# A change to a kernel

A Trainium2 kernel in raw Bass. Each change is traced through the code before it is run; then its result is given, and at the end why.

## The inputs

From the reference program:

~~~python
D_MODEL = 1024
BATCH = 1
SEQ = 512
DEPTH = 2
HEAD_DIM = 64
ROPE_THETA = 500000.0
ROPE_FRAC = 4
EPS = 1e-6
Q_BLOCK = 128
A_WIDTH = D_MODEL // 2
A_GROUPS = 4
A_GDIM = A_WIDTH // A_GROUPS
A_CHUNK = 128
B_HEADS = 8
B_QK_DIM = 32
B_V_DIM = 2 * B_QK_DIM
B_WIDTH = B_HEADS * B_V_DIM
C_WIDTH = D_MODEL // 2
C_KERNEL = 31
D_HEADS = 8
D_KV_GROUPS = 2
D_WIDTH = D_HEADS * HEAD_DIM
CMP_BLOCK = 32
CMP_STRIDE = 16
CMP_HIDDEN = 2 * HEAD_DIM
SLC_BLOCK = 64
SLC_TOPK = 16
WINDOW = 512
MEM_TOKENS = 256
M_HEADS = 4
M_WIDTH = M_HEADS * HEAD_DIM
MIX_WIDTH = A_WIDTH + B_WIDTH + M_WIDTH
EVEN_SPLITS = (A_WIDTH, A_WIDTH, A_WIDTH,
               2 * B_HEADS * B_QK_DIM, 2 * B_HEADS * B_QK_DIM, B_WIDTH, B_WIDTH,
               M_WIDTH, M_WIDTH)
ODD_SPLITS = (C_WIDTH, C_WIDTH, C_WIDTH,
              D_WIDTH, 6 * D_KV_GROUPS * HEAD_DIM, 3 * D_HEADS, D_WIDTH,
              M_WIDTH, M_WIDTH)
EVEN_IN = sum(EVEN_SPLITS)
ODD_IN = sum(ODD_SPLITS)
DEPTH_2 = 1
def setup_inputs(seed=0):
    out = dict(first_inputs(seed))
    for name, value in second_inputs(seed + 1).items():
        if name != "x":
            out[name + "_2"] = value
    return out
def setup_inputs(seed=0):
    import zlib
    import numpy as np
    out = dict(_drawn_inputs(seed))
    spreads = {}
    factors = {'mem_norm': 8.0,
     'l0_a_vnorm': 5.561,
     'l0_b_qnorm': 2.946,
     'l0_b_knorm': 2.867,
     'l0_b_lk1': 3.547,
     'l0_b_lq2': 8.0,
     'l0_b_subln': 3.591,
     'l0_m_qnorm': 8.0,
     'l0_m_knorm': 8.0,
     'l1_c_conv_b': 4.697,
     'l1_c_norm': 3.549,
     'l1_d_qnorm': 8.0,
     'l1_d_knorm': 8.0,
     'l1_d_cmp_pos_k': 8.0,
     'l1_d_cmp_pos_v': 8.0,
     'l1_m_qnorm': 8.0,
     'l1_m_knorm': 8.0,
     'ctx_2': 2.706,
     'ada_b_2': 2.668,
     'norm1_g_2': 5.609,
     'norm2_g_2': 3.759,
     'dn_norm_g_2': 7.281,
     'q_a_norm_g_2': 8.0,
     'kv_a_norm_g_2': 8.0,
     'q_norm_g_2': 8.0,
     'k_norm_g_2': 8.0}
    for name, (base, spread) in spreads.items():
        noise = np.random.default_rng([zlib.crc32(name.encode()), seed]).standard_normal(out[name].shape)
        drawn = base * np.exp(spread * noise) if base else spread * noise
        out[name] = jnp.asarray(drawn.astype(out[name].dtype))
    for name, factor in factors.items():
        out[name] = (out[name] * factor).astype(out[name].dtype)
    return out
~~~

## The kernel

This version passes the check below. Parts that the changes do not touch are left out, as marked.

~~~python
from contextlib import ExitStack
import math
import numpy as np
import concourse.bass as bass
from concourse import mybir
F32 = mybir.dt.float32
ALU = mybir.AluOpType
ACT = mybir.ActivationFunctionType
AX_X = mybir.AxisListType.X
P = 128
D = 1024
KD = D // P
# ... lines 13 to 24 left out
        self.sem = sem
# ... lines 26 to 30 left out
        self.sem = sem
# ... lines 32 to 36 left out
class Kit:
# ... lines 38 to 42 left out
        self.ps = stack.enter_context(nc.psum_tensor("banks", [P, 8, 512], F32))
# ... lines 44 to 54 left out
        sem = self.sem(name)
# ... lines 56 to 63 left out
    def part(self, name, tiles=1):
        const, at, n = self.place[name]
        c = const[:, at:at + n]
        return c if tiles == 1 else c.rearrange("p (t n) -> p t n", t=tiles)
# ... lines 68 to 80 left out
        before = self.goal[i - SLOTS] if i >= SLOTS else 0
# ... lines 82 to 103 left out
class ExpertStream:
    ROOM = 2 * 1408
    def __init__(self, kit, ring, early, a):
        self.kit = kit
        flat = ring[:, :, :].rearrange("p s n -> p (s n)")
        self.rooms = [early[:, i, :] for i in range(early.shape[1])]
        self.rooms += [flat[:, i * self.ROOM:(i + 1) * self.ROOM] for i in range(4)]
        self.slots = 0
# ... lines 112 to 161 left out
def columns(n0, n1, step=512):
    return [(a, min(step, n1 - a)) for a in range(n0, n1, step)]
def project(kit, stream, matrix, units, engines=2, ahead=SLOTS):
# ... lines 165 to 171 left out
    flat = [u for _, us in work for u in us]
# ... lines 173 to 213 left out
    def __init__(self, kit, stream, work, banks, follows=None):
        self.kit, self.stream, self.banks, self.follows = kit, stream, banks, follows
        self.groups, self.first, u = [], [], 0
        for matrix, units in work:
# ... lines 218 to 223 left out
        self.flat = [x for _, _, us, _ in self.groups for x in us]
# ... lines 225 to 234 left out
    def tensor(self, pe, before=None, halves=None, behind=None):
        kit = self.kit
        for i, first, us, nk in self.groups:
# ... lines 238 to 270 left out
        self.kit, self.stream, self.groups = kit, stream, matrix.groups
# ... lines 272 to 277 left out
        self.turned = kit.counter("ada_turned", 1)
# ... lines 279 to 283 left out
        kit = self.kit
# ... lines 285 to 299 left out
        kit, nc = self.kit, self.kit.nc
# ... lines 301 to 325 left out
        kit = self.kit
# ... lines 327 to 344 left out
def norm_and_turn(kit, src, tiles, dst, gain, shift=None, rows=None, sync=None, landed=None, roots=None):
# ... lines 346 to 358 left out
        turned = kit.counter("turned", T * ng)
# ... lines 360 to 422 left out
    turned = kit.counter("turned", G)
    taken = [kit.counter("taken_dve", (G + 1) // 2), kit.counter("taken_act", G // 2)]
    def bank(g):
        srcs, dst = groups[g]
# ... lines 427 to 454 left out
        sums = kit.sb(st, "prob_sums", [P, 4, 2])
        inv = kit.sb(st, "inverse_sums", [P, 4, 2])
# ... lines 457 to 461 left out
        turned = kit.counter("probs_turned", U)
# ... lines 463 to 553 left out
                        step(dve, nc.vector.tensor_tensor(s[:, 0, :], s[:, 0, :], x["mask"][0], ALU.add))
# ... lines 555 to 562 left out
                        step(dve, nc.vector.tensor_tensor(p[:, 0, :], p[:, 0, :], x["mask"][1], ALU.mult))
# ... lines 564 to 594 left out
def attend_twins(kit, units, groups, compressed=None, room=None, out_room=None):
# ... lines 596 to 601 left out
        sums = kit.sb(st, "prob_sums", [P, G, 2, 8])
# ... lines 603 to 607 left out
        turned = kit.counter("probs_turned", U)
# ... lines 609 to 715 left out
        elementwise(kit, vector=vector, scalar=scalar, gpsimd=gpsimd, tensor=tensor)
def attend_joined(kit, units, finishes):
    nc = kit.nc
    U = len(units)
    with ExitStack() as st:
# ... lines 721 to 723 left out
        sums = kit.sb(st, "prob_sums", [P, 4, 2])
        inv = kit.sb(st, "inverse_sums", [P, 4, 2])
# ... lines 726 to 732 left out
        turned = kit.counter("probs_turned", U)
# ... lines 734 to 842 left out
        def gpsimd(pool):
            for u in range(U):
# ... lines 845 to 847 left out
                nc.gpsimd.tensor_tensor(diagonal[:, u % 3, :, :], kit.ident.unsqueeze(1).broadcast_to([P, 2, P]),
                                        weights[:, u % 4, :].unsqueeze(2).broadcast_to([P, 2, P]), ALU.mult).then_inc(weighted.sem, 1)
        elementwise(kit, vector=vector, scalar=scalar, gpsimd=gpsimd, tensor=tensor)
class CompressedBranch:
    def __init__(self, kit, st, qT, kcT, values, gates, out):
        self.kit, self.qT, self.kcT, self.values, self.gates, self.out = kit, qT, kcT, values, gates, out
# ... lines 854 to 860 left out
        self.turned = kit.counter("compressed_turned", TX)
# ... lines 862 to 867 left out
        kit, nc = self.kit, self.kit.nc
# ... lines 869 to 887 left out
    def vector(self, dve):
        kit, nc = self.kit, self.kit.nc
        step = kit.dve_step
# ... lines 891 to 895 left out
        def shift(t):
# ... lines 897 to 901 left out
            nc.vector.tensor_tensor(self.seen(t), self.seen(t), bc(s), ALU.subtract).then_inc(self.shifted.sem, 1)
# ... lines 903 to 916 left out
    def scalar(self, act):
        kit, nc = self.kit, self.kit.nc
# ... lines 919 to 921 left out
        for t in range(TX):
            act.wait_ge(self.turned.sem, self.turned(t + 1))
            nc.scalar.activation(self.pT[:, t, :, :], kit.ps[:, 2 * t:2 * t + 2, 0:P], ACT.Copy).then_inc(self.kept.sem, 1)
        for t in range(TX):
            act.wait_ge(self.summed.sem, self.summed(t + 1))
            nc.scalar.activation(self.out[:, t, :], kit.ps[:, 4 + t, :], ACT.Copy).then_inc(self.parked.sem, 1)
def mean_squares(kit, dve, sq, ms, parts):
    nc = kit.nc
    at = 0
    for src, _, _ in parts:
# ... lines 932 to 937 left out
    return kit.nc.scalar.activation(ms, ms, ACT.Sqrt, bias=kit.eps[0:ms.shape[0], :])
# ... lines 939 to 942 left out
    at = 0
    for src, dst, _ in parts:
        n, G, d = src.shape
        ins = nc.vector.tensor_tensor(dst, src, ms[0:n, at:at + G].unsqueeze(2).broadcast_to([n, G, d]), ALU.mult)
        at += G
    kit.dve_step(dve, ins)
    for src, dst, gain in parts:
        n, G, d = src.shape
        g = gain if len(gain.shape) == 3 else gain.unsqueeze(1).broadcast_to([n, G, d])
        ins = nc.vector.tensor_tensor(dst, dst, g, ALU.mult)
# ... lines 953 to 955 left out
    step = kit.dve_step
# ... lines 957 to 974 left out
CHUNK = 64
# ... lines 976 to 981 left out
    row, col = i[:, None], i[None, :]
# ... lines 983 to 1001 left out
def second_constant_parts():
    i = np.arange(P)
    row, col = i[:, None], i[None, :]
    same = (row // CHUNK) == (col // CHUNK)
    parts = {}
    for d, before in (("f", col < row), ("b", col > row)):
# ... lines 1008 to 1015 left out
    while s < CHUNK:
        pair = (row // (2 * s)) == (col // (2 * s))
        level = (pair & (row % (2 * s) >= s) & (col % (2 * s) < s)) * 1.0
# ... lines 1019 to 1030 left out
    at, place = 0, {}
# ... lines 1032 to 1094 left out
def elementwise(kit, vector=None, scalar=None, gpsimd=None, tensor=None, sync=None):
# ... lines 1096 to 1111 left out
def project_mix(kit, stream, matrix, x, mix, mixT, early, roots, vector, scalar):
# ... lines 1113 to 1118 left out
    turned = kit.counter("turned", NK)
# ... lines 1120 to 1123 left out
    sums = kit.counter("row_sums", TX)
    with ExitStack() as st:
# ... lines 1126 to 1163 left out
        def act_program(act):
            def keep(i):
                act.wait_ge(turned.sem, turned(i + 1))
                nc.scalar.activation(mixT[:, ks[i], :].rearrange("p (t n) -> p t n", t=TX), bank(i), ACT.Copy).then_inc(kept.sem, 1)
# ... lines 1168 to 1190 left out
        elementwise(kit, vector=dve_program, scalar=act_program, tensor=tensor, sync=sync)
def opening(kit, stream, a, const, x, memT, hT, g_in, pairs, modulation, spare):
    nc = kit.nc
    step = kit.dve_step
# ... lines 1195 to 1209 left out
        sums = kit.counter("row_sums", R)
        rooted = kit.counter("roots_ready", 2)
        scaled = kit.counter("rows_scaled", R)
        turned = kit.counter("turned", 2 * R)
# ... lines 1214 to 1300 left out
        elementwise(kit, vector=vector, scalar=scalar, tensor=tensor, sync=sync)
    return loaded
def first_layer(kit, stream, m, a, const, x, memT, cols, rows_park, row_roots):
    nc = kit.nc
    step = kit.dve_step
    with ExitStack() as st:
# ... lines 1307 to 1332 left out
        with ExitStack() as hs:
# ... lines 1334 to 1350 left out
            heads = lambda v, d: v.rearrange("p (h d) -> p h d", d=d)
# ... lines 1352 to 1399 left out
            def tensor(pe):
# ... lines 1401 to 1416 left out
                def mix(pe):
                    pe.wait_ge(masked.sem, masked(1))
# ... lines 1419 to 1424 left out
            masked = kit.counter("spatial_masked", 1)
# ... lines 1426 to 1442 left out
            def vector(dve):
# ... lines 1444 to 1471 left out
                nc.vector.tensor_tensor(wsT[:, :, :], wsT[:, :, :], kit.part("upper").unsqueeze(1).broadcast_to([P, 4, P]), ALU.mult).then_inc(masked.sem, 1)
# ... lines 1473 to 1516 left out
def second_rows(kit, st, stream, m, hT, memT, at):
    nc = kit.nc
    step = kit.dve_step
    tb, conv_a, conv_y, raw, mem_kv, yc, vc, cw, cwT, cb, posT, w2, dqk, mqk, PAD = (
        at[n] for n in ("tb", "conv_a", "conv_y", "raw", "mem_kv", "yc", "vc", "cw", "cwT", "cb", "posT", "w2", "dqk", "mqk", "PAD"))
# ... lines 1522 to 1535 left out
    sums = kit.counter("mean_squares_ready", 2)
    roots = kit.counter("roots_ready", 2)
    rows_ready = kit.counter("rows_scaled", 1)
    heads = lambda v: v.rearrange("p (h d) -> p h d", d=64)
# ... lines 1540 to 1555 left out
    def units(n0, nn):
# ... lines 1557 to 1561 left out
        off = n0 - (1024 if n0 < 2048 else 1280)
# ... lines 1563 to 1580 left out
    for dst, n0, nf in ((at["qT"], DQ, 4), (at["mqT"], MQ, 2)):
# ... lines 1582 to 1591 left out
    turned = kit.counter("turned", len(turns))
# ... lines 1593 to 1634 left out
    def scalar(act):
# ... lines 1636 to 1641 left out
        for u in range(flow.total):
# ... lines 1643 to 1648 left out
            if u == last:
                for i in range(1, len(turns), 2):
                    act.wait_ge(turned.sem, turned(i + 1))
                    nc.scalar.activation(turns[i][1], turn_bank(i), ACT.Copy).then_inc(turns_taken[1].sem, 1)
# ... lines 1653 to 1706 left out
    elementwise(kit, vector=vector, scalar=scalar, tensor=tensor, sync=sync)
def second_layer(kit, stream, m, a, x, memT, row_roots):
    nc = kit.nc
    step = kit.dve_step
# ... lines 1711 to 1809 left out
TA = TC + TX
# ... lines 1811 to 1844 left out
    step = kit.dve_step
# ... lines 1846 to 1875 left out
def second_opening(kit, a, x, const, hT, cwT, gx, g12, cols, scratch, parks, row_roots):
    nc = kit.nc
    step = kit.dve_step
    R = TX + TC
    NT = 3 * HEADS
    flat = scratch[:, :, :].rearrange("p c n -> p (c n)")
# ... lines 1882 to 1895 left out
        sums = kit.counter("row_sums", TC)
        rooted = kit.counter("roots_ready", 1)
        scaled = kit.counter("rows_scaled", R)
        turned = kit.counter("turned", 2 * R + NT // 4)
# ... lines 1900 to 1984 left out
        elementwise(kit, vector=vector, scalar=scalar, tensor=tensor, sync=sync)
    return parked
def project_and_convolve(kit, stream, matrix, hT, qk, raw_v, small, cwT, parked, pairs):
    nc = kit.nc
    step = kit.dve_step
# ... lines 1990 to 1995 left out
    with ExitStack() as st:
# ... lines 1997 to 2066 left out
        def scalar(act):
# ... lines 2068 to 2079 left out
            for c in range(NT):
# ... lines 2081 to 2084 left out
                for part, (seg, n) in enumerate(((SEG_C, CTX), (SEG_X, SEQ))):
                    u = 2 * c + part
                    act.wait_ge(products.sem, products(u + 1))
                    nc.scalar.activation(tile(c)[:, seg:seg + n], kit.ps[:, bank(u), 0:n], ACT.Copy).then_inc(taken.sem, 1)
            silu(NT - 1)
            for s in range(0, n_small, 2):
                act.wait_ge(products.sem, products(2 * NT + s + 1))
                dst, src = small_part(s)
                nc.scalar.activation(dst, src, ACT.Copy).then_inc(taken.sem, 1)
# ... lines 2094 to 2130 left out
        elementwise(kit, vector=vector, scalar=scalar, tensor=tensor, sync=sync)
class DeltaChain:
    def __init__(self, kit, hg, space, batches):
        self.hg = hg
        self.heads = slice(4 * hg, 4 * hg + 4)
        rooms = []
        def room(n):
            at = sum(rooms)
            rooms.append(4 * n)
            return space[:, at:at + 4 * n].rearrange("p (h n) -> p h n", h=4)
# ... lines 2141 to 2147 stand in the diff
        X = len([b for b in batches if b[1] >= TC])
# ... lines 2149 to 2155 stand in the diff
        self.scores_summed, self.scores_ready, self.queries_landed, self.queries_ready = (
            sig("scores_summed", X), sig("scores_ready", X), sig("queries_landed", 16 * X), sig("queries_ready", X))
        self.rows_summed, self.residual_ready, self.v_new_ready, self.state_ready = sig("rows_summed", 3 * N - 2), sig("residual_ready", N), sig("v_new_ready", N), sig("state_ready", N)
# ... lines 2159 to 2167 stand in the diff
    H = HEADS
    HALVES = (slice(0, CHUNK), slice(CHUNK, P))
    W = 2 * TA * H
    def at(t):
        return SEG_C + t * P if t < TC else SEG_X + (t - TC) * P
    with ExitStack() as st:
        sb = lambda name, shape: kit.sb(st, name, shape)
# ... lines 2175 to 2178 left out
        beta = sb("beta", [P, 2, TA, H])
# ... lines 2180 to 2213 left out
        def turn_v(pe, i):
            if i >= 4:
                act = i - 4 in by_act
                pe.wait_ge(v_taken[act].sem, v_taken[act]((by_act if act else by_dve).index(i - 4) + 1))
# ... lines 2218 to 2224 left out
        def flat(v):
            return v[:, :, :, :].rearrange("p r t h -> p (r t h)")
        def vector(dve):
# ... lines 2228 to 2251 left out
            for r in range(2):
                first, later = HALVES if r == 0 else HALVES[::-1]
# ... lines 2254 to 2263 left out
        def scalar(act):
            astep = kit.act_step
            astep(act, nc.scalar.activation(beta[:, 0, :, :], ab[:, :, 16:24], ACT.Sigmoid))
            nc.scalar.activation(beta[:, 1, :, :], ab[:, :, 24:32], ACT.Sigmoid).then_inc(given.sem, 1)
# ... lines 2268 to 2274 left out
            nc.scalar.activation(flat(eg), flat(cum), ACT.Exp).then_inc(given.sem, 1)
            nc.scalar.activation(flat(egl), flat(rest), ACT.Exp)
            nc.scalar.activation(flat(chunk_decay), flat(chunk_decay), ACT.Exp).then_inc(given.sem, 1)
            for i in by_act[3:]:
                take_v(act, i)
        def tensor(pe):
# ... lines 2281 to 2285 left out
            nc.tensor.matmul(kit.ps[:, 1, 0:W], kit.part("same"), flat(g), start=True, stop=True)
            nc.tensor.matmul(kit.ps[:, 1, W:2 * W], kit.part("other"), flat(g), start=True, stop=True)
            pe.wait_ge(given.sem, given(1))
            nc.tensor.matmul(kit.ps[:, 0, W:2 * W], kit.part("swap_pairs"), flat(beta), start=True, stop=True).then_inc(summed.sem, 1)
# ... lines 2290 to 2293 left out
            nc.tensor.transpose(kit.ps[0:W, 2, P:2 * P], flat(eg), kit.ident).then_inc(summed.sem, 1)
            for i in range(17, G):
                turn_v(pe, i)
        elementwise(kit, vector=vector, scalar=scalar, tensor=tensor, sync=sync)
        batches = []
# ... lines 2299 to 2301 left out
        N = len(batches)
        LEVELS = [2, 4, 8, 16, 32]
        chains = [DeltaChain(kit, hg, spaces[hg], batches) for hg in range(2)]
# ... lines 2305 to 2313 left out
        def in_order(r):
            return HALVES if r == 0 else HALVES[::-1]
# ... lines 2316 to 2318 left out
        def per_row(c, v, b, n):
            r, t = batches[b]
            return v[:, r, t, c.heads].unsqueeze(2).broadcast_to([P, 4, n])
        def key_tile(c, b, h, part=slice(0, P)):
            t = batches[b][1]
            return qk[:, 8 + 4 * c.hg + h, at(t) + part.start:at(t) + part.stop]
        def sync_loads(sp):
            sp.wait_ge(parked.sem, parked(32))
            for b, (r, t) in enumerate(batches):
                w = (r * TA + t) * H
                for c in chains:
                    if b:
                        sp.wait_ge(c.solver_ready.sem, c.solver_ready(b))
# ... lines 2332 to 2334 left out
                    sp.dma_start(c.decay.rearrange("p h n -> p (h n)"), row_bc(src)).then_inc(c.rows_landed.sem, 16)
                for c in chains:
                    if with_out(b):
                        if outs(b):
                            sp.wait_ge(c.out_summed.sem, c.out_summed(outs(b)))
                        src = rows_park[1, w + 4 * c.hg:w + 4 * c.hg + 4, :].rearrange("h n -> (h n)")
                        sp.dma_start(c.queries.rearrange("p h n -> p (h n)"), row_bc(src)).then_inc(c.queries_landed.sem, 16)
        def tensor_steps(pe):
            def keys(c, b):
# ... lines 2344 to 2393 stand in the diff
                    return
                n = outs(b)
                if n:
                    r = 0 if n <= TX else 1
                    pe.wait_ge(c.out_taken[r].sem, c.out_taken[r](n - r * TX))
                for h in range(4):
# ... lines 2400 to 2409 left out
            def solve(c, s):
                pe.wait_ge(c.residual_ready.sem, c.residual_ready(s + 1))
                pe.wait_ge(c.solver_ready.sem, c.solver_ready(s + 1))
                for h in range(4):
                    ins = nc.tensor.matmul(c.full(3)[:, h, :], c.solver[:, h, :], c.values[:, h, :], start=True, stop=True)
                ins.then_inc(c.rows_summed.sem, 1)
# ... lines 2416 to 2433 left out
            left, right = chains
            for it in range(N + 1):
                if it == N:
                    for piece in (scores, seen, solve, output):
                        for c in chains:
                            piece(c, it - 1)
                    continue
                stating = it > 0
                for c in chains:
                    keys(c, it)
                if stating:
# ... lines 2445 to 2474 stand in the diff
                    pool.wait_ge(c.turned_ready.sem, c.turned_ready(7 * b - 5))
                d = "bf"[batches[b][0]]
                nc.gpsimd.tensor_tensor(c.base_mask, over_heads(f"level_{d}1"), per_row(c, pair_beta, b, CHUNK), ALU.mult).then_inc(c.base_ready.sem, 1)
            def mask(c, b, i):
                if i >= 2:
                    pool.wait_ge(c.z_summed.sem, c.z_summed(6 * b + i - 1))
                else:
                    pool.wait_ge(c.turned_ready.sem, c.turned_ready(7 * b + 1))
                d = "fb"[batches[b][0]]
                nc.gpsimd.tensor_tensor(c.odd if i % 2 else c.even, c.matrix, over_heads(f"level_{d}{LEVELS[i]}"), ALU.mult).then_inc(c.masked.sem, 1)
            def shift(c, b):
# ... lines 2486 to 2488 left out
                decay = c.decay.rearrange("p h (a n) -> p h a n", a=2)
                kit.pool_step(pool, nc.gpsimd.tensor_tensor(decay, decay, by_half, ALU.subtract))
                nc.gpsimd.tensor_tensor(c.decay, c.decay, over_heads("unseen_" + "fb"[r]), ALU.subtract).then_inc(c.shifted.sem, 1)
            def values(c, b):
# ... lines 2493 to 2496 left out
                nc.gpsimd.tensor_tensor(c.values, v, per_row(c, beta, b, P), ALU.mult).then_inc(c.values_ready.sem, 1)
            def rest_keys(c, b):
# ... lines 2499 to 2504 left out
                nc.gpsimd.tensor_tensor(c.keys_rest, k, per_row(c, egl, b, P), ALU.mult).then_inc(c.rest_ready.sem, 1)
            def queries(c, b):
# ... lines 2507 to 2510 left out
                nc.gpsimd.tensor_tensor(c.queries, c.queries, qk[:, c.heads, at(t):at(t) + P], ALU.mult).then_inc(c.queries_ready.sem, 1)
# ... lines 2512 to 2532 left out
        def scalar_steps(act):
            def off(c, b):
                r, t = batches[b]
                first, later = in_order(r)
                act.wait_ge(c.keys_summed.sem, c.keys_summed(b + 1))
                for h in range(4):
                    ins = nc.scalar.activation(c.matrix_off[later, h, :], c.low(3)[later, h, :], ACT.Identity, scale=beta[later, r, t, 4 * c.hg + h:4 * c.hg + h + 1], bias=0.0)
                ins.then_inc(c.off_ready.sem, 1)
            def level(c, b, i):
# ... lines 2542 to 2555 stand in the diff
            def new_values(c, s):
                act.wait_ge(c.rows_summed.sem, c.rows_summed(row_products(s) + 2))
                nc.scalar.activation(c.v_new, c.full(3), ACT.Copy).then_inc(c.v_new_ready.sem, 1)
            def output(c, s):
                r, t = batches[s]
                if t < TC or r:
                    return
                act.wait_ge(c.out_summed.sem, c.out_summed(outs(s) + 1))
                dst = o[:, t - TC, 512 * c.hg:512 * c.hg + 512].rearrange("p (h n) -> p h n", h=4)
                nc.scalar.activation(dst, c.full(2), ACT.Copy).then_inc(c.out_taken[0].sem, 1)
            for it in range(N + 1):
                inverting, stating = it < N, it > 0
                if inverting:
# ... lines 2569 to 2581 stand in the diff
                    if stating and i == 4:
                        for c in chains:
                            output(c, it - 1)
                if inverting:
                    for c in chains:
                        off_level(c, it)
# ... lines 2588 to 2609 stand in the diff
                    dve.wait_ge(c.rows_summed.sem, c.rows_summed(row_products(b - 1) + 2))
                if b in (0, TA):
                    nc.vector.memset(c.solver[later, :, first], 0.0)
                dve.wait_ge(c.turned_ready.sem, c.turned_ready(7 * b + 7))
                dve.wait_ge(c.decay_ready.sem, c.decay_ready(b + 1))
                for o_rows in HALVES:
# ... lines 2616 to 2623 stand in the diff
                dve.wait_ge(c.scores_summed.sem, c.scores_summed(outs(b) + 1))
                nc.vector.tensor_tensor(c.scores, c.full(2), c.decay, ALU.mult).then_inc(c.scores_ready.sem, 1)
            def residual(c, s):
                r, t = batches[s]
                dve.wait_ge(c.rows_summed.sem, c.rows_summed(row_products(s) + 1))
                dve.wait_ge(c.values_ready.sem, c.values_ready(s + 1))
                for h in range(4):
# ... lines 2631 to 2654 left out
            for it in range(N + 1):
                inverting, stating = it < N, it > 0
                if inverting:
                    for c in chains:
                        matrix(c, it)
                if stating:
                    for c in chains:
# ... lines 2662 to 2673 stand in the diff
                    for c in chains:
                        output(c, it - 1)
                if inverting:
                    for c in chains:
                        solver_own(c, it)
                    for c in chains:
                        solver_off(c, it)
        elementwise(kit, tensor=tensor_steps, gpsimd=gpsimd_steps, scalar=scalar_steps, vector=vector_steps, sync=sync_loads)
def second_half(kit, stream, m, a, x, out, place, parked, cols):
    nc = kit.nc
    step = kit.dve_step
    x_park, h_park, s_park, y_park, rows_park = parked
    heads = lambda v, d: v.rearrange("p (h d) -> p h d", d=d)
# ... lines 2687 to 2698 left out
def mix_branches(kit, stream, m, a, x, parked, g2, cols, rows, normed, early, weights, router):
    nc = kit.nc
    step = kit.dve_step
# ... lines 2702 to 2704 left out
    with ExitStack() as st:
# ... lines 2706 to 2715 left out
        turned = kit.counter("turned", JOBS + 2 * TX)
# ... lines 2717 to 2823 left out
        def keep(eng, side, j):
            eng.wait_ge(turned.sem, turned(j + 1))
            if side:
                nc.scalar.activation(job(j)[1], bank(j), ACT.Copy).then_inc(kept[1].sem, 1)
# ... lines 2828 to 2887 left out
        elementwise(kit, vector=vector, scalar=scalar, tensor=tensor, sync=sync)
def rope_axes(kit, dve, tmp, v, cos, sin):
    nc = kit.nc
    step = kit.dve_step
# ... lines 2892 to 2903 left out
def latent_attention(kit, stream, m, a, x, s_park, h_park, y_park, more):
    nc = kit.nc
    step = kit.dve_step
    heads = lambda v, d: v.rearrange("p (h d) -> p h d", d=d)
    with ExitStack() as st:
# ... lines 2909 to 2924 left out
        with ExitStack() as es:
# ... lines 2926 to 2942 left out
            inverse = kit.counter("sums_emptied", 3)
# ... lines 2944 to 3012 left out
            def vector(dve):
# ... lines 3014 to 3046 left out
                def complete_keys(g):
                    flow.wait_taken(dve, first_kv + TA * (g + 1))
                    part = mk[:, :, 2 * g:2 * g + 2]
                    step(dve, nc.vector.tensor_tensor(part, part, msr.unsqueeze(2).broadcast_to([P, TA, 2]), ALU.add))
                    dve.sem_inc(sums.sem, 1)
                def invert_keys(g):
                    dve.wait_ge(roots.sem, roots(4 + g))
                    part = mk[:, :, 2 * g:2 * g + 2]
                    ins = nc.vector.reciprocal(part, part)
                    if g < 3:
                        ins.then_inc(inverse.sem, 1)
# ... lines 3058 to 3085 left out
            def gpsimd(pool):
                for g in range(3):
                    pool.wait_ge(inverse.sem, inverse(g + 1))
# ... lines 3089 to 3091 left out
def latent_heads(kit, q, kv, kr, key_scale, x):
# ... lines 3093 to 3096 left out
    with ExitStack() as st:
# ... lines 3098 to 3105 left out
        sums = kit.sb(st, "prob_sums", [P, 8])
        inv = kit.sb(st, "inverse_sums", [P, 8])
# ... lines 3108 to 3113 left out
        turned = kit.counter("probs_turned", U)
# ... lines 3115 to 3192 left out
        def keep_head(eng, side, h, j):
# ... lines 3194 to 3197 left out
            if side:
                nc.scalar.activation(dst, job_bank(h, j), ACT.Copy).then_inc(head_kept[1].sem, 1)
            else:
                nc.vector.tensor_copy(dst, job_bank(h, j)).then_inc(head_kept[0].sem, 1)
        def keep_probs(eng, side, u):
# ... lines 3203 to 3205 left out
            if side:
                nc.scalar.activation(probs_turned[:, u % 2, 1, :], kit.ps[:, 5, 0:HALF], ACT.Copy).then_inc(kept[1].sem, 1)
# ... lines 3208 to 3254 left out
        elementwise(kit, vector=vector, scalar=scalar, gpsimd=gpsimd, tensor=tensor)
def experts(kit, a, x, g2, shift2, rows, normed, weights, out):
    nc = kit.nc
    step = kit.dve_step
    E = N_EXPERTS
    SLOTS_ALL = E * CAP
    with ExitStack() as st:
# ... lines 3262 to 3440 left out
        def scalar(act):
            keep_chosen(act, 0, 0)
            for p in range(pairs):
# ... lines 3444 to 3446 left out
                for g, (f0, f1) in enumerate(blocks):
                    act.wait_ge(hid_turned.sem, hid_turned(3 * p + g + 1))
                    nc.scalar.activation(hidT[:, f0:f1, :].rearrange("p f n -> p (f n)"), kit.ps[:, g, 0:(f1 - f0) * P], ACT.Copy).then_inc(hid_kept.sem, 1)
# ... lines 3450 to 3480 left out
        elementwise(kit, vector=vector, scalar=scalar, gpsimd=gpsimd, tensor=tensor, sync=sync)
# ... lines 3482 to 3491 left out
        kit = Kit(nc, stack)
# ... lines 3493 to 3529 left out
~~~

## The check

Each version is built for the chip and then run in the instruction-level simulator with its race detector on. The run must end, and the outputs must be finite and agree with the reference within bounds. A version can fail by a data race, a semaphore race, a deadlock, NaN or inf, wrong values, a read of memory that it has not written, or a refusal by the build. The simulator fills memory that was never written with NaN and refuses most reads of bytes that still belong to an earlier tile. The race detector takes semaphore waits and drains, with what follows from them, as order. Queue order serves between TensorE's matmuls and transposes, except in the row-tile case below; on another engine it does not order a compute instruction's write after an earlier compute instruction's read, whatever the distance. It also counts as data races, when nothing orders them, two engines on one PSUM bank and 32-partition quadrant, reads included; two matmuls from different row tiles of one tiling mode into one bank and quadrant; and two Pool instructions in which different Q7 cores both read or both write the same 16 partitions, the cores being counted from each operand's start partition. A wait on an engine's compute instruction covers its earlier compute instructions. Most reads of SBUF or PSUM bytes last written under another tensor's name are refused, padding included.

## Change 1, to the kernel above

~~~diff
--- before.py
+++ after.py
@@ -2141,7 +2141,7 @@
         self.matrix, self.matrix_off, self.even, self.odd, self.base_mask = (room(CHUNK) for _ in range(5))
         self.turned, self.z, self.inverse = (room(CHUNK) for _ in range(3))
         at = sum(rooms) - 8 * CHUNK
-        self.z_and_inverse = space[:, at:at + 8 * CHUNK]
+        self.z_and_inverse = space[:, at:at + 8 * CHUNK].rearrange("p (j h n) -> p h j n", j=2, h=4)
         self.decay, self.solver, self.scores, self.keys_rest = (room(P) for _ in range(4))
         self.values, self.v_new, self.queries, self.state = (room(P) for _ in range(4))
         N = len(batches)
@@ -2149,7 +2149,8 @@
         sig = lambda n, c: kit.counter(f"{n}_{hg}", c)
         self.keys_summed, self.base_ready, self.off_ready, self.solver_ready = (sig(n, N) for n in ("keys_summed", "base_ready", "off_ready", "solver_ready"))
         self.masked, self.dt_summed = sig("masked", 5 * N), sig("dt_summed", 5 * N)
-        self.z_summed, self.z_ready, self.d_summed = (sig(n, 6 * N) for n in ("z_summed", "z_ready", "d_summed"))
+        self.d_summed = sig("d_summed", 7 * N)
+        self.z_summed, self.z_ready = (sig(n, 6 * N) for n in ("z_summed", "z_ready"))
         self.turned_ready, self.inverse_ready = sig("turned_ready", 7 * N), sig("inverse_ready", 5 * N)
         self.rows_landed, self.shifted, self.decay_ready = sig("rows_landed", 16 * N), sig("shifted", N), sig("decay_ready", N)
         self.values_ready, self.rest_ready = sig("values_ready", N), sig("rest_ready", N - 2)
@@ -2159,9 +2160,13 @@
         self.out_summed = sig("out_summed", X)
         self.out_taken = [sig("out_taken_act", X // 2), sig("out_taken_dve", X // 2)]
         self.full = lambda b: kit.ps[:, 4 * hg + b, :].rearrange("p (h n) -> p h n", h=4)
-        self.flat = lambda b: kit.ps[:, 4 * hg + b, :]
         self.low = lambda b: kit.ps[:, 4 * hg + b, 0:256].rearrange("p (h n) -> p h n", h=4)
-        self.high = lambda b: kit.ps[:, 4 * hg + b, 256:512].rearrange("p (h n) -> p h n", h=4)
+        two = kit.ps[:, 4 * hg:4 * hg + 2, :].rearrange("p b n -> p (b n)")
+        slots = two[:, 0:768].rearrange("p (h s) -> p h s", h=4)
+        self.level_sums, self.base_sums = slots[:, :, 0:CHUNK], slots[:, :, CHUNK:2 * CHUNK]
+        self.level_and_base = slots[:, :, 0:2 * CHUNK].rearrange("p h (j n) -> p h j n", j=2)
+        self.inverse_sums = two[:, 768:1024].rearrange("p (h n) -> p h n", h=4)
+        self.keys_sums = two[:, 0:384].rearrange("p (a s) -> p a s", a=2)[:, :, CHUNK:3 * CHUNK].rearrange("p a (b n) -> p a b n", b=2)
 def delta_net(kit, qk, v_tok, v_groups, small, s_park, al, dt, scratch, o):
     nc = kit.nc
     step = kit.dve_step
@@ -2344,50 +2349,78 @@
                 first, later = in_order(batches[b][0])
                 for h in range(4):
                     for o_rows in HALVES:
-                        nc.tensor.matmul(c.high(0)[o_rows, h, :], key_tile(c, b, h, o_rows), key_tile(c, b, h, o_rows), start=True, stop=True, tile_position=(0, o_rows.start))
+                        nc.tensor.matmul(c.keys_sums[o_rows, h // 2, h % 2, :], key_tile(c, b, h, o_rows), key_tile(c, b, h, o_rows), start=True, stop=True, tile_position=(0, o_rows.start))
                 if b:
                     pe.wait_ge(c.state_ready.sem, c.state_ready(b))
                 for h in range(4):
                     ins = nc.tensor.matmul(c.low(3)[later, h, :], key_tile(c, b, h, later), key_tile(c, b, h, first), start=True, stop=True, tile_position=(0, later.start))
                 ins.then_inc(c.keys_summed.sem, 1)
-            def level(c, b, i):
-                n = 5 * b + i
-                pe.wait_ge(c.masked.sem, c.masked(n + 1))
+            def beside(h, o_rows):
+                return o_rows if h == 3 else HALVES[1 - HALVES.index(o_rows)]
+            def level_begin(c, b, i):
+                pe.wait_ge(c.masked.sem, c.masked(5 * b + i + 1))
                 pe.wait_ge(c.turned_ready.sem, c.turned_ready(7 * b + 2 + i))
+                if i:
+                    pe.wait_ge(c.inverse_ready.sem, c.inverse_ready(5 * b + i))
+                elif b:
+                    pe.wait_ge(c.solver_ready.sem, c.solver_ready(b))
+            def level_head(c, b, i, h):
                 mask = c.odd if i % 2 else c.even
-                for h in range(4):
-                    for o_rows, other in (HALVES, HALVES[::-1]):
-                        ins = nc.tensor.matmul(c.low(0)[other, h, :], mask[o_rows, h, :], c.turned[o_rows, h, :], start=True, stop=True, tile_position=(o_rows.start, other.start))
-                        if i == 0:
-                            ins = nc.tensor.matmul(c.high(0)[other, h, :], c.turned[o_rows, h, :], kit.part("ident_half")[o_rows], start=True, stop=True, tile_position=(o_rows.start, other.start))
-                ins.then_inc(c.z_summed.sem, 1)
-            def update(c, b, i):
+                for o_rows in HALVES:
+                    p = beside(h, o_rows)
+                    ins = nc.tensor.matmul(c.level_sums[p, h, :], mask[o_rows, h, :], c.turned[o_rows, h, :], start=True, stop=True, tile_position=(o_rows.start, p.start))
+                    if i == 0:
+                        ins = nc.tensor.matmul(c.base_sums[p, h, :], c.turned[o_rows, h, :], kit.part("ident_half")[o_rows], start=True, stop=True, tile_position=(o_rows.start, p.start))
+                if h == 3:
+                    ins.then_inc(c.z_summed.sem, 1)
+            def update_begin(c, b, i):
                 pe.wait_ge(c.z_ready.sem, c.z_ready(6 * b + i + 1))
                 if i:
                     pe.wait_ge(c.inverse_ready.sem, c.inverse_ready(5 * b + i))
-                if b and i == 0:
-                    pe.wait_ge(c.solver_ready.sem, c.solver_ready(b))
-                first, later = in_order(batches[b][0])
+            def turned_head(c, b, i, h):
+                for o_rows in HALVES:
+                    p = beside(h, o_rows)
+                    ins = nc.tensor.matmul(c.level_sums[o_rows, h, :], c.inverse[p, h, :], c.z[p, h, :], start=True, stop=True, tile_position=(p.start, o_rows.start))
+                if h == 3:
+                    ins.then_inc(c.dt_summed.sem, 1)
+            def inverse_head(c, b, i, h):
+                for p in HALVES:
+                    ins = nc.tensor.matmul(c.inverse_sums[p, h, :], c.z[p, h, :], c.inverse[p, h, :], start=True, stop=True, tile_position=(p.start, p.start))
+                if h == 3:
+                    ins.then_inc(c.d_summed.sem, 1)
+            def update_alone(c, b, i):
                 for h in range(4):
-                    for o_rows, other in (HALVES, HALVES[::-1]):
-                        turned = nc.tensor.matmul(c.low(0)[other, h, :], c.inverse[o_rows, h, :], c.z[o_rows, h, :], start=True, stop=True, tile_position=(o_rows.start, other.start))
-                    for o_rows in HALVES if i < 4 else (later,):
-                        ins = nc.tensor.matmul(c.low(1)[o_rows, h, :], c.z[o_rows, h, :], c.inverse[o_rows, h, :], start=True, stop=True, tile_position=(o_rows.start, o_rows.start))
-                turned.then_inc(c.dt_summed.sem, 1)
-                ins.then_inc(c.d_summed.sem, 1)
-            def off(c, b):
-                first, later = in_order(batches[b][0])
+                    inverse_head(c, b, i, h)
+                    turned_head(c, b, i, h)
+            def update_and_level(c, b, i, other, b2, i2):
+                for h in range(3):
+                    level_head(other, b2, i2, h)
+                    inverse_head(c, b, i, h)
+                turned_head(c, b, i, 0)
+                level_head(other, b2, i2, 3)
+                turned_head(c, b, i, 1)
+                inverse_head(c, b, i, 3)
+                turned_head(c, b, i, 2)
+                turned_head(c, b, i, 3)
+            def off_begin(c, b):
                 pe.wait_ge(c.off_ready.sem, c.off_ready(b + 1))
                 pe.wait_ge(c.turned_ready.sem, c.turned_ready(7 * b + 7))
-                for h in range(4):
-                    ins = nc.tensor.matmul(c.low(0)[later, h, :], c.matrix_off[later, h, :], c.turned[later, h, :], start=True, stop=True, tile_position=(later.start, later.start))
-                ins.then_inc(c.z_summed.sem, 1)
-            def cross(c, b):
+                pe.wait_ge(c.inverse_ready.sem, c.inverse_ready(5 * b + 5))
+            def off_head(c, b, h):
                 first, later = in_order(batches[b][0])
-                pe.wait_ge(c.z_ready.sem, c.z_ready(6 * b + 6))
-                pe.wait_ge(c.inverse_ready.sem, c.inverse_ready(5 * b + 5))
-                for h in range(4):
-                    ins = nc.tensor.matmul(c.low(1)[first, h, :], c.inverse[later, h, :], c.z[later, h, :], start=True, stop=True, tile_position=(later.start, first.start))
+                p = beside(h, first)
+                ins = nc.tensor.matmul(c.level_sums[p, h, :], c.matrix_off[later, h, :], c.turned[later, h, :], start=True, stop=True, tile_position=(later.start, p.start))
+                if h == 3:
+                    ins.then_inc(c.z_summed.sem, 1)
+            def cross(c, b, heads):
+                first, later = in_order(batches[b][0])
+                if 3 in heads:
+                    pe.wait_ge(c.d_summed.sem, c.d_summed(7 * b + 6))
+                else:
+                    pe.wait_ge(c.z_ready.sem, c.z_ready(6 * b + 6))
+                for h in heads:
+                    p = beside(h, first)
+                    ins = nc.tensor.matmul(c.inverse_sums[first, h, :], c.inverse[p, h, :], c.z[p, h, :], start=True, stop=True, tile_position=(p.start, first.start))
                 ins.then_inc(c.d_summed.sem, 1)
             def scores(c, b):
                 if not with_out(b):
@@ -2445,30 +2478,43 @@
                     for c in chains:
                         scores(c, it - 1)
                 for i in range(5):
-                    for c in chains:
-                        level(c, it, i)
+                    level_begin(left, it, i)
+                    if i:
+                        update_begin(right, it, i - 1)
+                        update_and_level(right, it, i - 1, left, it, i)
+                    else:
+                        for h in range(4):
+                            level_head(left, it, 0, h)
                     if stating and i == 0:
                         seen(left, it - 1)
+                    if stating and i == 1:
+                        solve(left, it - 1)
                     if stating and i == 2:
                         solve(right, it - 1)
                     if stating and i == 3:
                         outer(left, it - 1)
                     if stating and i == 4:
                         outer(right, it - 1)
-                    for c in chains:
-                        update(c, it, i)
+                    level_begin(right, it, i)
+                    update_begin(left, it, i)
+                    update_and_level(left, it, i, right, it, i)
                     if stating and i == 0:
                         seen(right, it - 1)
-                    if stating and i == 1:
-                        solve(left, it - 1)
                     if stating and i == 2:
                         output(left, it - 1)
                     if stating and i == 3:
                         output(right, it - 1)
-                for c in chains:
-                    off(c, it)
-                for c in chains:
-                    cross(c, it)
+                update_begin(right, it, 4)
+                update_alone(right, it, 4)
+                off_begin(left, it)
+                for h in range(4):
+                    off_head(left, it, h)
+                off_begin(right, it)
+                for h in range(4):
+                    off_head(right, it, h)
+                for heads in ((0, 1, 2), (3,)):
+                    for c in chains:
+                        cross(c, it, heads)
         def gpsimd_steps(pool):
             def base(c, b):
                 if b:
@@ -2542,14 +2588,13 @@
                 n = 6 * b + i
                 act.wait_ge(c.z_summed.sem, c.z_summed(n + 1))
                 if n:
-                    act.wait_ge(c.d_summed.sem, c.d_summed(n))
-                dst, src = (c.z, c.low(0)) if i else (c.z_and_inverse, c.flat(0))
+                    act.wait_ge(c.d_summed.sem, c.d_summed(7 * b + i))
+                dst, src = (c.z, c.level_sums) if i else (c.z_and_inverse, c.level_and_base)
                 nc.scalar.activation(dst, src, ACT.Copy).then_inc(c.z_ready.sem, 1)
             def off_level(c, b):
-                first, later = in_order(batches[b][0])
                 act.wait_ge(c.z_summed.sem, c.z_summed(6 * b + 6))
-                act.wait_ge(c.d_summed.sem, c.d_summed(6 * b + 5))
-                nc.scalar.activation(c.z[later], c.low(0)[later], ACT.Copy).then_inc(c.z_ready.sem, 1)
+                act.wait_ge(c.d_summed.sem, c.d_summed(7 * b + 5))
+                nc.scalar.activation(c.z, c.level_sums, ACT.Copy).then_inc(c.z_ready.sem, 1)
             def decays(c, b):
                 act.wait_ge(c.shifted.sem, c.shifted(b + 1))
                 nc.scalar.activation(c.decay, c.decay, ACT.Exp).then_inc(c.decay_ready.sem, 1)
@@ -2569,13 +2614,12 @@
                     for c in chains:
                         off(c, it)
                 for i in range(5):
-                    if stating and i == 2:
-                        new_values(chains[0], it - 1)
                     if inverting:
-                        for c in chains:
-                            level(c, it, i)
-                    if stating and i == 2:
-                        new_values(chains[1], it - 1)
+                        level(chains[0], it, i)
+                    if stating and 1 <= i <= 2:
+                        new_values(chains[i - 1], it - 1)
+                    if inverting:
+                        level(chains[1], it, i)
                     if inverting and i == 3:
                         for c in chains:
                             decays(c, it)
@@ -2588,22 +2632,21 @@
         def vector_steps(dve):
             def matrix(c, b):
                 dve.wait_ge(c.keys_summed.sem, c.keys_summed(b + 1))
-                nc.vector.tensor_tensor(c.matrix, c.high(0), per_row(c, beta, b, CHUNK), ALU.mult).then_inc(c.turned_ready.sem, 1)
+                two = lambda v: v.rearrange("p (a b) n -> p a b n", a=2)
+                r, t = batches[b]
+                betas = beta[:, r, t, c.heads].rearrange("p (a b) -> p a b", a=2).unsqueeze(3).broadcast_to([P, 2, 2, CHUNK])
+                nc.vector.tensor_tensor(two(c.matrix), c.keys_sums, betas, ALU.mult).then_inc(c.turned_ready.sem, 1)
                 if b:
                     dve.wait_ge(c.solver_ready.sem, c.solver_ready(b))
                 dve.wait_ge(c.base_ready.sem, c.base_ready(b + 1))
-                step(dve, nc.vector.tensor_tensor(c.turned, c.high(0), c.base_mask, ALU.mult))
+                step(dve, nc.vector.tensor_tensor(two(c.turned), c.keys_sums, two(c.base_mask), ALU.mult))
                 nc.vector.tensor_tensor(c.turned, c.turned, over_heads("ident_half"), ALU.add).then_inc(c.turned_ready.sem, 1)
             def turned_update(c, b, i):
                 dve.wait_ge(c.dt_summed.sem, c.dt_summed(5 * b + i + 1))
-                nc.vector.tensor_tensor(c.turned, c.turned, c.low(0), ALU.subtract).then_inc(c.turned_ready.sem, 1)
+                nc.vector.tensor_tensor(c.turned, c.turned, c.level_sums, ALU.subtract).then_inc(c.turned_ready.sem, 1)
             def inverse_update(c, b, i):
-                dve.wait_ge(c.d_summed.sem, c.d_summed(6 * b + i + 1))
-                if i < 4:
-                    nc.vector.tensor_tensor(c.inverse, c.inverse, c.low(1), ALU.subtract).then_inc(c.inverse_ready.sem, 1)
-                else:
-                    first, later = in_order(batches[b][0])
-                    nc.vector.tensor_tensor(c.inverse[later], c.inverse[later], c.low(1)[later], ALU.subtract).then_inc(c.inverse_ready.sem, 1)
+                dve.wait_ge(c.d_summed.sem, c.d_summed(7 * b + i + 1))
+                nc.vector.tensor_tensor(c.inverse, c.inverse, c.inverse_sums, ALU.subtract).then_inc(c.inverse_ready.sem, 1)
             def solver_own(c, b):
                 first, later = in_order(batches[b][0])
                 if b:
@@ -2616,8 +2659,8 @@
                     nc.vector.tensor_tensor(c.solver[o_rows, :, o_rows], c.turned[o_rows], c.decay[o_rows, :, o_rows], ALU.mult)
             def solver_off(c, b):
                 first, later = in_order(batches[b][0])
-                dve.wait_ge(c.d_summed.sem, c.d_summed(6 * b + 6))
-                nc.vector.scalar_tensor_tensor(c.solver[first, :, later], c.low(1)[first], -1.0, c.decay[first, :, later], ALU.mult, ALU.mult).then_inc(c.solver_ready.sem, 1)
+                dve.wait_ge(c.d_summed.sem, c.d_summed(7 * b + 7))
+                nc.vector.scalar_tensor_tensor(c.solver[first, :, later], c.inverse_sums[first], -1.0, c.decay[first, :, later], ALU.mult, ALU.mult).then_inc(c.solver_ready.sem, 1)
             def scores(c, b):
                 if not with_out(b):
                     return
@@ -2662,12 +2705,13 @@
                         scores(c, it - 1)
                 for i in range(5):
                     if inverting:
-                        for c in chains:
-                            turned_update(c, it, i)
-                        for c in chains:
-                            inverse_update(c, it, i)
+                        turned_update(chains[0], it, i)
+                        inverse_update(chains[0], it, i)
                     if stating and i < 2:
                         residual(chains[i], it - 1)
+                    if inverting:
+                        turned_update(chains[1], it, i)
+                        inverse_update(chains[1], it, i)
                     if stating and i >= 3:
                         state(chains[i - 3], it - 1)
                 if stating:
~~~

### Trace

1. Hunks in order.
   - `z_and_inverse` becomes a `p h j n` view of the same space.
   - `d_summed` is resized from 6N to 7N.
   - `flat` and `high` go. New PSUM views over banks 0 and 1 of each chain: `level_sums`, `base_sums`, `level_and_base`, `inverse_sums`, `keys_sums`.
   - TensorE: `keys` writes `keys_sums`; `level`, `update`, `off` and `cross` are split per head, with new row tiles and waits.
   - TensorE loop: the two chains are staggered and `solve(left)` moves forward within i=1.
   - ScalarE: `level` and `off_level` read the new views; `new_values` moves.
   - VectorE: `matrix`, the updates and `solver_off` read the new views; the chain order is interleaved.

2. Columns. `two` has 1024 columns. Head h has level at 192h and base at 192h+64: 0–128, 192–320, 384–512 in bank 0, and 576–704 in bank 1 for h=3. `inverse_sums` is 768–1024, the second half of bank 1. `keys_sums` with s=192, slice 64:192, gives 64, 128, 256, 320, all in bank 0. Does a matmul cross a bank? Each writes 64 columns and head 2 ends exactly at 512, so none does. Head 3 does not meet `inverse_sums` (704 < 768).

3. Operand shapes. `z` and `inverse` are the last 512 columns of `rooms` at that point, so `at = sum(rooms) - 8 * CHUNK` starts at `z`; j=0 is `z`, j=1 `inverse`. Source and destination are both [P,4,2,64]. ScalarE reads two banks in one instruction, which the Trainium skill's advanced-details page allows. `two(c.matrix)`, `keys_sums` and `betas` are [P,2,2,64], three free dims, the form Pool's `decay` subtract also has. Each VectorE op has one PSUM input.

4. Arithmetic of `beside`. For h<3, `p` is the other half; for h=3, the same half. `base_sums[p]` holds the transpose of `turned[o_rows]`, and `level_sums[p]` the product from `o_rows`. `turned_head` takes `c.inverse[p]`, `c.z[p]` back to `o_rows`, so the pairing holds for every head. `off_head` reads `later` and puts the result at `beside(h, first)`: `later` for h<3, `first` for h=3. `inverse` there belongs to `turned[first]` in both cases, so `cross` multiplies the same pair as before and lands in `inverse_sums[first]`. Updating both halves at i=4 touches, for each head, one half no later step uses; harmless.

5. Row tiles. Bank 0 (h<3): `level_head` and `turned_head` both write each half from the other half. Bank 1: head 3 and `inverse_head` write each half from itself. Steady levels therefore keep one row tile per bank and quadrant. Does `off_head` break this? For h<3 it writes bank 0 `later` from `later`; `off_begin` waits `turned_ready(7b+7)`, which follows `dt_summed`, so the crossed writes are over. For h=3 it writes bank 1 `first` from `later`; the new `inverse_ready(5b+5)` wait puts the i=4 `inverse_head` behind it.

6. `cross` on heads 0–2 writes bank 1 `first` from `later`, the same tile as `off_head` 3. Head 3 writes it from `first`. The wait `d_summed(7b+6)` is met only after the first piece completes. Count for b=0: five from `inverse_head`, then 6 and 7 from the two pieces; b=1 begins at 7, matching `d_summed(7 * b + i)`, and b=N-1 ends at 7N. The next batch's levels return bank 0 `later` to row tile `first`; `cross` had waited `z_ready(6b+6)`, which follows `off_head`'s `z_summed`. `keys` contracts all 128 rows, a different tiling mode. Closed.

7. Bank sharing between engines. ScalarE `level` now reads bank 1 as well, so could it meet VectorE's `inverse_update`? `level_begin` waits `inverse_ready(5b+i)` before the matmuls that raise `z_summed`; closed. At i=0, b>0, `solver_ready(b)` covers `solver_off`'s bank 1 read. Could `inverse_update` read bank 1 after `inverse_head` 3 while `turned_head` 3 still writes it? VectorE has already passed `turned_update`'s wait on `dt_summed`, raised by that last `turned_head`. TensorE's next writes on the chain wait both `turned_ready` and `inverse_ready`, or `z_ready` after ScalarE. `keys` of the next batch rewrites bank 0 after `z_ready(6b+6)` and `turned_ready(7b+7)`.

8. SBUF reuse. `d_summed(7b+i)` comes before the last `turned_head`s, so can `level` overwrite `z` early? It also waits `z_summed(6b+i+1)`, whose matmuls waited `turned_ready(7b+2+i)`, behind `dt_summed`. `off_level` is covered likewise. At i=0, `d_summed(7b)` covers both `cross` pieces' reads of `z` and `inverse`. `off_level` copies all of `level_sums`; cells `off_head` skips hold i=4 sums, so nothing unwritten is read. `inverse` in place at i reads what i-1 wrote: its `d_summed` follows TensorE's `inverse_ready` wait.

9. Deadlock, middle batch. TensorE i=0: left level, `seen(left)`, left update with right level, `seen(right)`. VectorE: left updates, `residual(left)`, then right updates. TensorE i=1: left level 1 needs the left updates and Pool's mask; right update 0 needs ScalarE `level(right,0)`; then `solve(left)` needs `residual(left)`, already ahead of the right updates on VectorE. ScalarE i=1: `level(left,1)`, `new_values(left)` after that `solve`, `level(right,1)`, whose products follow `solve(left)` on TensorE. i=2 repeats with `solve(right)`, whose residual VectorE makes in i=1 after left updates 1, issued before right updates 1. TensorE's second half of i=1 gives left update 1 before i=2's `solve`. No cycle. i=3 and 4: `outer` needs `v_new` from ScalarE i=1 and 2; VectorE's `state` follows right updates 3, done by TensorE in i=4's first call, after `outer(left)`.

10. Last parts. `update_alone(right, 4)` feeds VectorE's last right updates; `off_begin(left)` needs only left's. At `it == N`, TensorE runs `scores`, `seen`, `solve`, `output`; ScalarE's moved `new_values` and VectorE's residuals still follow in chain order. For i of 2 and more Pool's masks wait on `z_summed` of two levels back, and before that on `turned_ready(7b+1)` from VectorE's `matrix`, issued earlier in every case. Pool's program order and the waits in `seen`, `outer` and `state` are left out; `keys` waits `state_ready` before bank 3, and printed `solve` uses bank 3, so no printed line puts them on bank 1.

11. Weighing. No printed line leaves a bank, tile or count open. The riskiest access is head 3's `cross` into bank 1 from the other row tile, closed by `pe.wait_ge(c.d_summed.sem, c.d_summed(7 * b + 6))`; next is ScalarE's bank 1 read, closed by the `inverse_ready` wait in `level_begin`. The remaining doubt is in the omitted Pool order. The forecast is a pass.

Verdict before the run: it passes the check (chance of passing: 85 in 100).

### Result

The version passed the check. It also gave the right result on a Trainium2 chip.

## Why change 1 passed

A near version failed with a data race:

~~~text
PsumBankConflict: PSUM bank conflict (core 0): PE WRITE(banks) and the earlier PE WRITE(banks) both use PSUM bank 1, partitions 0-31, and nothing orders them: the earlier instruction is PE instruction #3143 and engine PE is only synchronized with PE instructions through #3136. PSUM collision: two Tensor Engine matmuls from different row tiles (stationary operands at SBUF partitions 64 and 0, tiling mode 64x64) write the same PSUM bank quadrant (partitions 0-63 and 0-63) without ordering. The PE array runs different row tiles of one tiling mode concurrently; on trn2 this is NRT error 1004 (PSUM_COLLISION) at 4 or more fp32 columns per matmul and silently wrong sums at 1-2 columns.
[cut]
~~~

From that version to this one (the hunks that bear on the fault; 4 others are left out):

~~~diff
--- before.py
+++ after.py
@@ -2412,9 +2413,11 @@
                 if h == 3:
                     ins.then_inc(c.z_summed.sem, 1)
-            def cross(c, b):
+            def cross(c, b, heads):
                 first, later = in_order(batches[b][0])
-                pe.wait_ge(c.z_ready.sem, c.z_ready(6 * b + 6))
-                pe.wait_ge(c.inverse_ready.sem, c.inverse_ready(5 * b + 5))
-                for h in range(4):
+                if 3 in heads:
+                    pe.wait_ge(c.d_summed.sem, c.d_summed(7 * b + 6))
+                else:
+                    pe.wait_ge(c.z_ready.sem, c.z_ready(6 * b + 6))
+                for h in heads:
                     p = beside(h, first)
                     ins = nc.tensor.matmul(c.inverse_sums[first, h, :], c.inverse[p, h, :], c.z[p, h, :], start=True, stop=True, tile_position=(p.start, first.start))
@@ -2510,6 +2513,7 @@
                 for h in range(4):
                     off_head(right, it, h)
-                cross(left, it)
-                cross(right, it)
+                for heads in ((0, 1, 2), (3,)):
+                    for c in chains:
+                        cross(c, it, heads)
         def gpsimd_steps(pool):
             def base(c, b):
~~~

The easiest place to break was `cross`, in PSUM bank 1. With `p = beside(h, first)`, heads 0, 1 and 2 take their stationary operand from `later`, and head 3 takes it from `first`. All four write `c.inverse_sums[first, h, :]`, so two row tiles write the same bank and quadrants.

The line that keeps it right is `pe.wait_ge(c.d_summed.sem, c.d_summed(7 * b + 6))`. The loop `for heads in ((0, 1, 2), (3,)):` gives the first piece an increment of its own. The count runs five from `inverse_head`, a sixth from heads 0–2 and a seventh from head 3.

The near version ran `for h in range(4):` behind only `z_ready` and `inverse_ready`, so nothing separated head 2 from head 3. Its message names PE against PE in bank 1 with stationary operands at partitions 64 and 0. With `first` at 0–63 that is likely heads 2 and 3 of the left chain. The message does not print the lines.

The rule, that queue order does not serve across row tiles of one tiling mode that write one PSUM bank and quadrant, stands in the check, the message and the Trainium skill's PSUM page. At 64 fp32 columns per matmul, the message and that page both give error 1004 on trn2. No chip run of the near version is shown.

The trace in hindsight. The forecast was right. Step 6 decided it: it saw heads 0–2 write from `later` and head 3 from `first`, and closed the pair with `d_summed(7b+6)`. The recount agrees: five, then 6 and 7, with the next batch starting at 7 and the last ending at 7N. Step 11 named the same access as the riskiest.



Steps 9 and 10 leaned in part on left-out lines: the bodies and waits of `seen`, `outer` and `state`, and Pool's program order. The simulator pass settles that doubt for the checker, and the reported chip result shows that one version giving correct output there.

To carry over. When matmuls are moved between row tiles, list for each PSUM bank and quadrant the stationary start partition of every write, head by head. Where it changes within one tiling mode, find a wait or an explicit drain that covers the earlier tile's completion, since PE queue order does not serve there.
